# A change to a kernel

A Trainium2 kernel in raw Bass. Each change is traced through the code before it is run; then its result is given, and at the end why.

## The inputs

From the reference program:

~~~python
D_MODEL = 1024
BATCH = 1
SEQ = 256
DEPTH = 2
HEAD_DIM = 64
CHUNK = 64
FOX_HEADS = 4
FOX_BLOCK = 128
GLA_HEADS = 4
GLA_LOWRANK = 16
GLA_TAU = 16.0
RET_HEADS = 4
ROPE_THETA = 10000.0
SSD_HEADS = 8
SSD_GROUPS = 2
SSD_STATE = 64
SSD_CONV = 4
SSD_INNER = SSD_HEADS * HEAD_DIM
SSD_CONV_CH = SSD_INNER + 2 * SSD_GROUPS * SSD_STATE
FOX_W = FOX_HEADS * HEAD_DIM
GLA_W = GLA_HEADS * HEAD_DIM
RET_W = RET_HEADS * HEAD_DIM
N_BRANCH = 4
FFN_HIDDEN = ((8 * D_MODEL + 3 * 256 - 1) // (3 * 256)) * 256
NORM_EPS = 1e-6
IN_SPLITS = (FOX_W, FOX_W, FOX_W, FOX_HEADS,
             GLA_W, GLA_W, GLA_W, GLA_LOWRANK, GLA_W,
             RET_W, RET_W, RET_W, RET_W,
             SSD_INNER, SSD_CONV_CH, SSD_HEADS,
             N_BRANCH * D_MODEL)
N_IN = sum(IN_SPLITS)
N_BRANCHES = 4
BRANCH_WIDTH = D_MODEL // N_BRANCHES
MOBA_HEADS = 4
MOBA_HEAD_DIM = BRANCH_WIDTH // MOBA_HEADS
MOBA_BLOCK = 256
MOBA_TOPK = 3
Q_BLOCK = 128
CONV_WIDTH = 3
DIFF_HEADS = 4
def setup_inputs(seed=0):
    out = dict(first_inputs(seed))
    for name, value in second_inputs(seed + 1).items():
        if name != "x":
            out[name + "_2"] = value
    return out
def setup_inputs(seed=0):
    import zlib
    import numpy as np
    out = dict(_drawn_inputs(seed))
    spreads = {}
    factors = {'fox_qn': 3.825,
     'fox_kn': 5.695,
     'gla_norm': 2.858,
     'ret_norm': 2.851,
     'ssd_conv_b': 3.059,
     'diff_lambda_2': 2.89,
     'ssd_norm': 2.985,
     'diff_subln_g_2': 3.668,
     'pool_scale_2': 2.999,
     'ffn_norm_g_2': 2.861}
    for name, (base, spread) in spreads.items():
        noise = np.random.default_rng([zlib.crc32(name.encode()), seed]).standard_normal(out[name].shape)
        drawn = base * np.exp(spread * noise) if base else spread * noise
        out[name] = jnp.asarray(drawn.astype(out[name].dtype))
    for name, factor in factors.items():
        out[name] = (out[name] * factor).astype(out[name].dtype)
    return out
~~~

## The kernel

This version passes the check below. Parts that the changes do not touch are left out, as marked.

~~~python
import math
from contextlib import ExitStack
import numpy as np
import concourse.bass as bass
from concourse import mybir
F32 = mybir.dt.float32
F32R = mybir.dt.float32r
I32 = mybir.dt.int32
U32 = mybir.dt.uint32
ALU = mybir.AluOpType
ACT = mybir.ActivationFunctionType
AX = mybir.AxisListType.X
P = 128
D = 1024
S = 256
KT = D // P
NT = S // P
L1 = 2
# ... lines 19 to 22 left out
NE = 8
# ... lines 24 to 26 left out
RAW = 6
# ... lines 28 to 33 left out
W1SMALL = [(1540, 16), (768, 4), (4116, 8)]
# ... lines 35 to 37 left out
def constants():
    a = np.arange(P)
    j, t = a[:, None], a[None, :]
    parts = [
        ("triu", (j <= t) * 1.0),
        ("ones", np.ones((P, P))),
        ("after", (j > t) * 1.0),
        ("trimid", (j <= t) * 1.0 - (j <= 63) * 1.0),
        ("clamp", np.concatenate([(j <= t) * BIG, np.full((P, P), BIG), (j <= t) * BIG], 1)),
        ("negmask", (t > j) * NEG),
        ("rel", np.concatenate([np.where(t >= j, t - j, 1e30), P + t - j], 1)),
        ("flip", (j + t == P - 1) * 1.0),
        ("half", (j // 64 == np.arange(2)[None]) * 1.0),
        ("halfs", (j // 64 == np.arange(2)[None]) * 0.125),
        ("quarter", (j // 32 == np.arange(4)[None]) * 32 ** -0.5),
        ("experts", np.zeros((P, 1)) + np.arange(NE)[None]),
        ("countdown", np.zeros((P, 1)) + NE - np.arange(NE)[None]),
        ("slots", np.zeros((P, 1)) + np.arange(P)[None]),
        ("freq", np.zeros((P, 1)) + (np.float32(10000.0) ** (-np.arange(32, dtype=np.float32) / np.float32(32)))[None]),
    ]
    at = 0
    for name, m in parts:
        CST[name] = (at, m.shape[1])
        at += m.shape[1]
    return np.concatenate([m.astype(np.float32) for _, m in parts], 1)
def identity():
    return np.eye(P, dtype=np.float32)
def bias_buckets():
    d = 255 - np.arange(384)
    n = np.maximum(d, 0)
    nf = np.maximum(n, 16).astype(np.float32)
    large = 16 + (np.log(nf / np.float32(16)) / np.float32(math.log(8.0)) * np.float32(16)).astype(np.int32)
    bucket = np.where(n < 16, n, np.minimum(large, 31))
    return np.concatenate([(bucket[None] == np.arange(32)[:, None]) * 1.0, (d < 0)[None] * NEG], 0).astype(np.float32)
def pool_matrices():
    s, t = np.arange(S)[:, None], np.arange(S)[None]
    out = []
    for w in (2, 4, 8, 16):
        m = ((s <= t) & (s > t - w)) / np.minimum(t + 1, w) - (s == t)
# ... lines 77 to 82 stand in the diff
    6: [("fs0", [0]), ("fs1", [1])], 7: [("fs2", [2]), ("fs3", [3])],
    8: [("ft0", [0]), ("ft1", [1])], 9: [("ft2", [2]), ("ft3", [3])],
    10: [("fy", [0])], 11: [("gt", [1, 2, 3])],
# ... lines 86 to 97 left out
def program(nc, a, out, stop=99):
    ctx = ExitStack()
    with ctx:
        ctx.enter_context(nc.allow_non_contiguous_dma("small parameters"))
# ... lines 102 to 105 left out
        top = [base + (-base) % 64]
        def sb(name, shape, dtype=F32, at=None):
            size = int(np.prod(shape[1:])) * 4
            if at is None:
                at = top[0]
                top[0] += size + (-size) % 32
                assert top[0] <= base + room, (name, top[0] - base, room)
            return nc.alloc_sbuf_tensor_at(name, shape, dtype, offset=at)
        ring_at = top[0]
        raw = sb("raw", [P, RAW, 2048])
        lo = sb("w_lo", [P, RAW, 2048], F32R, at=ring_at)
# ... lines 117 to 120 left out
        u_at = top[0]
        u = sb("u", [P, NT, 4096])
        g_at = top[0]
# ... lines 124 to 132 left out
        hrow = sb("hrow", [P, NT, D], at=g_at)
        rope_t = sb("rope_t", [P, 3, NT, 8, 32], at=g_at + 8192)
        sq = sb("sq", [P, NT, 512], at=g_at + 16384)
        fgain = sb("fgain", [P, D], at=g_at + 16384)
        NC = max(v[0] + v[1] for v in CST.values())
        cst = sb("cst", [P, NC])
        def C(name, lo_=0, n=None):
# ... lines 140 to 156 stand in the diff
        gw2 = sb("gw2", [16, L1, 256])
        rot = sb("rot", [P, 2, NT, 32])
        narT = sb("narT", [28, S])
        z = sb("z", [P, NT, 268])
        dtv = sb("dtv", [P, NT, 8])
        E_at = top[0]
        E = sb("E", [P, 6, 256])
        zlog = sb("zlog", [P, NT, 268], at=E_at)
        tg = sb("tg", [P, NT, 256], at=g_at + 28672)
        ysq = sb("ysq", [P, NT, 256], at=g_at + 30720)
        ctanh = sb("ctanh", [P, 2, S], at=g_at + 14336)
# ... lines 168 to 172 left out
        kE_at = top[0]
# ... lines 174 to 176 left out
        type1_end = top[0]
        top[0] = type1_at
        router = sb("router", [P, KT, NE])
        router_hi = sb("router_hi", [P, KT, NE], F32R)
        router_lo = sb("router_lo", [P, KT, NE], F32R)
        wgrp = sb("wgrp", [64, L1, 4, 64])
        biasT = sb("biasT", [P, 8, S])
        poolw = sb("poolw", [P, 4, 384])
        p2_at = top[0]
# ... lines 186 to 189 left out
        type2_end = top[0]
        top[0] = max(type1_end, type2_end)
        ybT = sb("ybT", [P, 2, S], at=u_at + 4 * 2560)
        plT = sb("plT", [64, 4, S], at=u_at + 4 * 2560 + 2048)
        onehot = sb("onehot", [33, 384], at=g_at + 20480)
# ... lines 195 to 201 stand in the diff
        gate8 = sb("gate8", [P, NT, 8], at=u_at + 15360)
        m8 = sb("m8", [P, NT, 8], at=u_at + 15424)
        i8 = sb("i8", [P, NT, 8], U32, at=u_at + 15488)
# ... lines 205 to 214 left out
        moe_sq = sb("moe_sq", [P, NT, D], at=g_at + 20480)
        jobs_f = sb("jobs_f", [P, 4], at=u_at + 16384)
        jobs_i = sb("jobs_i", [P, 4], I32, at=u_at + 16448)
        if top[0] > base + room:
# ... lines 219 to 222 left out
        def sem(name):
            return ctx.enter_context(nc.semaphore(name))
        full = [sem(f"bank_full{i}") for i in range(8)]
        free = [sem(f"bank_free{i}") for i in range(8)]
        raw_full = [sem(f"raw_full{i}") for i in range(RAW)]
        hi_ready = sem("hi_ready")
        lo_ready = sem("lo_ready")
# ... lines 230 to 241 stand in the diff
        route_m, route_e = sem("route_max"), sem("route_exp")
        chosen_ready, routed = sem("chosen_ready"), sem("routed")
        router_rounded, router_split = sem("router_rounded"), sem("router_split")
        rows_gained = sem("rows_gained")
        pick_ready = sem("pick_ready")
        gather_hi = sem("gather_hi")
        moe_gain_in = sem("moe_gain_in")
        dve_link, act_link, pool_link = sem("vector_link"), sem("scalar_link"), sem("pool_link")
        STEPS = dict(z_abs=1, z_log=1, decay=1, fox_ss=1, fox_rstd=1, fox_qn=1, builds=12, fox_max=4,
# ... lines 251 to 255 left out
        T = {name: sem(name) for name in STEPS}
        def at(name, l, n=1):
# ... lines 258 to 268 left out
        for l in range(L1):
            phases += [("norm", l, "mix1"), ("mix1", l), ("norm", l, "ffn1"), ("ffn1", l)]
        for l in range(L1):
# ... lines 272 to 277 left out
        for k in phases:
            XREADY.append(last_x)
# ... lines 280 to 303 left out
            else:
                J = FFJ[k[0]]
                FFB[k] = ffb
                if k[0] == "moe":
                    claim((k, "logits"), X[0])
                    claim((k, "router"), X[0])
# ... lines 310 to 381 left out
        def _(sp):
            def slot(c, it=0, eo=0, per=0):
                if c >= RAW:
                    sp.wait_ge(w_used, c - RAW + 1 + 6 * it + per * eo)
                return c % RAW
            def columns(c, w, k0, runs):
                s = slot(c)
                dst = raw[:, s, :].rearrange("p (k n) -> p k n", k=4)
                src = w.rearrange("(k p) n -> p k n", p=P)[:, k0:k0 + 4]
                if len(runs) == 1:
                    (f, n), = runs
                    sp.dma_start(dst[:, 0:2], src[:, 0:2, f:f + n]).then_inc(raw_full[s], 16)
                    sp.dma_start(dst[:, 2:4], src[:, 2:4, f:f + n]).then_inc(raw_full[s], 16)
                else:
                    for i, (f, n) in enumerate(runs):
                        sp.dma_start(dst[:, :, 256 * i:256 * i + n], src[:, :, f:f + n]).then_inc(raw_full[s], 16)
            def rows(c, w, k0):
                s = slot(c)
                for i in range(2):
                    sp.dma_start(raw[:, s, 1024 * i:1024 * i + 1024],
                                 w[(k0 + i) * P:(k0 + i + 1) * P, :]).then_inc(raw_full[s], 16)
            def feed_forward(c0, J, wa, wb, wd, eo=0, per=0):
                va, vb = (w.rearrange("(k p) n -> p k n", p=P) for w in (wa, wb))
                def up(j, it, c, k0):
                    s = slot(c0 + c, it, eo, per)
                    dst = raw[:, s, :].rearrange("p (k n) -> p k n", k=4)
                    f = j * FB + it * (2 * FB)
                    sp.dma_start(dst[:, :, 0:FB], va[:, k0:k0 + 4, bass.ds(f, FB)]).then_inc(raw_full[s], 16)
                    sp.dma_start(dst[:, :, FB:2 * FB], vb[:, k0:k0 + 4, bass.ds(f, FB)]).then_inc(raw_full[s], 16)
                def down(j, it, c):
                    s = slot(c0 + c, it, eo, per)
                    for i in range(2):
                        f = j * FB + i * P + it * (2 * FB)
# ... lines 415 to 440 stand in the diff
                if k[0] == "norm":
                    continue
                c0, l = CH[k], k[1]
                if k[0] in ("mix1", "mix2"):
                    w, runs, ups, wo = ((a["w_in"][l], W1RUNS, [a["w_up_a"][l], a["w_up_b"][l], a["w_up_c"][l], a["w_up_d"][l]],
# ... lines 446 to 453 stand in the diff
                    for wu in ups:
                        for k0 in range(0, wu.shape[0] // P, 2):
                            rows(c0, wu, k0)
                            c0 += 1
                    for k0 in range(0, KT, 2):
# ... lines 459 to 464 left out
                else:
# ... lines 466 to 469 left out
                    with sp.Fori(0, NE) as e:
                        job(e, e)
                    sp.wait_ge(routed, 1)
                    nj = sp.value_load(jobs_i[0:1, MORE:MORE + 1], min_val=NE, max_val=NE + MORE)
                    with sp.If(nj > NE):
                        with sp.Fori(NE, nj) as e:
                            job(e, sp.value_load(jobs_i[0:1, bass.ds(e - NE, 1)], min_val=0, max_val=NE - 1))
                    for i in range(2):
                        s = slot(c0 + i, 0, nj, 3 * J)
                        for h in range(2):
                            sp.dma_start(raw[:, s, 1024 * h:1024 * h + 1024], wts[2][0, 0:P, :]).then_inc(raw_full[s], 16)
            for t in range(NT):
                sp.wait_ge(norm_h, NT * len([k for k in phases if k[0] == "moe"]) + t + 1)
                sp.dma_start(out[t * P:t * P + P, :], hrow[:, t, :]).then_inc(stored, 16)
            sp.wait_ge(stored, 16 * NT)
        @block.tensor
        def _(pe):
            mm = nc.tensor.matmul
            ident = ident_t[:, :]
            def tr(dst, src):
                return nc.tensor.transpose(dst, src, ident)
            def gemm_half(banks, c, k0, start, stop, it=0):
                s, h = c % RAW, c % HI
# ... lines 493 to 501 left out
            def gemm_rows(banks, c, lhs, first, final, it=0, by_half=False):
                s, h = c % RAW, c % HI
# ... lines 504 to 525 left out
            def transposes_to(key, b, srcs):
                pe.wait_ge(free[b], use(key, b))
                for i, src in enumerate(srcs):
                    last = tr(bank[b][:, i * P:(i + 1) * P], src)
# ... lines 530 to 552 left out
            def attend1(k, pos):
                l = k[1]
                if pos == 0:
                    b, key = X[0], (k, "narrow")
# ... lines 557 to 559 left out
                    for kt in range(KT):
                        mm(o, wsm_hi[:, kt, :], xhi[:, kt, :], start=kt == 0, stop=False)
                        mm(o, wsm_hi[:, kt, :], xlo[:, kt, :], start=False, stop=False)
                        last = mm(o, wsm_lo[:, l, kt, :], xhi[:, kt, :], start=False, stop=kt == KT - 1)
                    last.then_inc(full[b], 1)
                elif pos == 1:
                    pe.wait_ge(free[X[0]], ev((k, "narrow"), X[0]))
# ... lines 567 to 573 left out
                    for t in range(NT):
                        last = mm(bank[b][:, t * 256:t * 256 + 256], narT[0:16, t * P:t * P + P], gw2[0:16, l, :], start=True, stop=True)
                    last.then_inc(full[b], 1)
                elif pos == 4:
                    pe.wait_ge(T["fox_qn"], at("fox_qn", l))
# ... lines 579 to 588 left out
                elif pos in (6, 7):
                    for h in (0, 1) if pos == 6 else (2, 3):
# ... lines 591 to 601 left out
                        mm(o[:, P:2 * P], C("ones"), Bld[:, h, 0:P], start=False, stop=False)
# ... lines 603 to 682 left out
            def attend2(k, pos):
# ... lines 684 to 708 left out
                elif pos == 8:
                    gemm_waits(k, 3)
                    if l == 0:
                        pe.wait_ge(par2_loaded, 16 * NPAR2)
# ... lines 713 to 754 left out
            def mixer(k):
# ... lines 756 to 760 left out
                for pos in range(2 * nb):
                    n, half = divmod(pos, 2)
# ... lines 763 to 766 left out
                    gemm_half(banks, c0 + pos, 4 * half, half == 0, half == 1)
                    if pos == 0:
                        for i in (2, 3):
                            pe.wait_ge(free[X[i]], ev(("norm", l, k[0]), X[i]))
                        if k == phases[1]:
                            pe.wait_ge(cst_loaded, 16)
# ... lines 773 to 814 left out
                def merged_columns(half):
                    pe.wait_ge(T[name], at(name, l, 2 * half + 2))
                    for i in (2 * half, 2 * half + 1):
# ... lines 818 to 827 left out
            def feed_forward(k, J):
                c0 = CH[k]
                def up(j, it, c, half):
                    if j == 0:
                        for i in (2 * half, 2 * half + 1):
                            pe.wait_ge(free[X[i]], ev(("norm", k[1], k[0]), X[i]))
                    banks = [gbank(j, t) for t in range(NT)]
                    if half == 0:
                        for b in banks:
                            pe.wait_ge(free[b], use((k, "U", j), b) + 2 * it)
                    gemm_half(banks, c0 + c, 4 * half, half == 0, half == 1, it)
# ... lines 839 to 871 left out
            def expert_job(k, J, e):
                c0, per = CH[k], 3 * J
                def up(j, it, c, half):
                    b = j % 2
                    if half == 0:
                        pe.wait_ge(free[b], use((k, "U", j), b) + 2 * it + JU[b] * e)
                    if j == 0:
                        pe.wait_ge(free[2 + half], ev((k, "gather"), 2 + half) + JU[2 + half] * e)
                    s, h = (c0 + c) % RAW, (c0 + c) % HI
                    pe.wait_ge(lo_ready, c0 + c + 1 + 6 * it + per * e)
                    for m in range(4):
                        kt, w = 4 * half + m, slice(m * 512, m * 512 + 512)
                        mm(bank[b][:, :], xhi[:, kt, 0:P], hi[:, h, w], start=kt == 0, stop=False)
                        mm(bank[b][:, :], xlo[:, kt, 0:P], hi[:, h, w], start=False, stop=False)
                        last = mm(bank[b][:, :], xhi[:, kt, 0:P], lo[:, s, w], start=False, stop=kt == KT - 1)
# ... lines 887 to 899 left out
                def down(j, it, c):
# ... lines 901 to 904 left out
                    s, h = (c0 + c) % RAW, (c0 + c) % HI
# ... lines 906 to 917 left out
            for k, ready in zip(phases, XREADY):
# ... lines 919 to 924 left out
                else:
# ... lines 926 to 929 left out
                    for kt in range(KT):
# ... lines 931 to 933 left out
                        last = mm(o, router_lo[:, kt, :], xhi[:, kt, :], start=False, stop=kt == KT - 1)
                    last.then_inc(full[b], 1)
                    pe.wait_ge(free[b], use((k, "router"), b))
# ... lines 937 to 943 left out
                    for o, m in ((8, "triu"), (16, "ones")):
                        mm(bank[b][:, o:o + 8], C("ones"), chosen[:, 0, :], start=True, stop=False)
# ... lines 946 to 952 left out
        def _(act):
# ... lines 954 to 958 left out
            def go(dst, src, f, **kw):
                return nc.scalar.activation(dst, src, f, **kw)
            def conv(c, it=0, eo=0, per=0):
                if c >= END and not per:
                    return
                act.wait_ge(raw_full[c % RAW], 32 * (c // RAW + 1) + 32 * it + 32 * (per // RAW) * eo)
                if c >= HI:
                    act.wait_ge(w_used, c - HI + 1 + 6 * it + per * eo)
                go(hi[:, c % HI, :], raw[:, c % RAW, :], ACT.Copy).then_inc(hi_ready, 1)
            def rsqrt(dst, src, n, eps, done):
                link(go(dst, src, ACT.Ln, scale=1.0 / n, bias=eps))
                go(dst, dst, ACT.Exp, scale=-0.5).then_inc(done, 1)
            def norm(k, n, ready, before=lambda t: None):
# ... lines 972 to 986 left out
                    return
                if k[2] == "moe":
# ... lines 989 to 995 stand in the diff
                    for j in range(2):
# ... lines 997 to 1005 stand in the diff
                        act.wait_ge(narrow_loaded, 16 * NNARROW)
                    go(wsm_hi[:, :, :], wsm[:, k[1]], ACT.Copy).then_inc(narrow_rounded, 1)
            def gain_col(k, kt):
                l, f = k[1], k[2]
                return cols1[:, l, kt:kt + 1] if f == "mix1" else cols1[:, l, 8 + kt:9 + kt] if f == "ffn1" \
                    else cols2[:, l, kt:kt + 1] if f == "mix2" else cols2[:, l, 8 + kt:9 + kt]
            def softmax_exp(key, b, h, dst, max_sem, max_val):
                act.wait_ge(max_sem, max_val)
                go(dst[:, 0:P], bank[b][:, 0:P], ACT.Exp, bias=small[:, 16 + 2 * h:17 + 2 * h], accum_out=small[:, 32 + h:33 + h])
                go(dst[:, P:3 * P], bank[b][:, P:3 * P], ACT.Exp, bias=small[:, 17 + 2 * h:18 + 2 * h],
                   accum_out=small[:, 36 + h:37 + h]).then_inc(free[b], 1)
            def evac(key, b, dst, src, f=ACT.Copy, **kw):
                go(dst, src, f, **kw).then_inc(free[b], 1)
# ... lines 1019 to 1040 left out
            def work1(k, pos):
# ... lines 1042 to 1048 left out
                if pos == 0:
                    wait_full((k, "narrow"), X[0])
# ... lines 1051 to 1057 left out
                elif pos == 4:
                    wait_full((k, "fqk"), X[1])
                    evac(0, X[1], kT[:, :, :].rearrange("p a b -> p (a b)"), bank[X[1]][:, :], scale=cols1[:, l, 27:28])
                    wait_full((k, "fqk"), X[0])
                    for m in range(2):
                        last = go(qM[:, m].rearrange("p a b -> p (a b)"), bank[X[0]][:, :], ACT.Copy, scale=cols1[:, l, 58 + m:59 + m])
# ... lines 1064 to 1177 left out
            def mixer(k):
# ... lines 1179 to 1181 left out
                for pos in range(2 * nb):
                    conv(c0 + pos + 2)
# ... lines 1184 to 1186 left out
                yc = cols1[:, l, 16:26] if first else cols2[:, l, 17:25]
                for i in range(ny):
                    hi_tiles(k, "yT", i, "y_hi" if first else "y_hi_b", l, yc)
                for pos in range(2 * nb, 2 * nb + ny):
                    conv(c0 + pos + 2)
                for i in range(4):
                    hi_tiles(k, "mT", i, "m_hi" if first else "m_hi_b", l, None)
                for pos in range(2 * nb + ny, 2 * nb + ny + 4):
                    conv(c0 + pos + 2)
            def feed_forward(k, J):
                c0 = CH[k]
                def up_done(j, it, c):
                    conv(c0 + c + 2, it)
# ... lines 1200 to 1207 left out
                walk(act, J, lambda j, it, c: conv(c0 + c + 2, it), turn, up_done, lambda j, it, c: conv(c0 + c + 2, it))
# ... lines 1209 to 1213 left out
            def expert_job(k, J, e):
                c0, per = CH[k], 3 * J
                def up_done(j, it, c):
                    conv(c0 + c + 2, it, e, per)
# ... lines 1218 to 1223 left out
                walk(act, J, lambda j, it, c: conv(c0 + c + 2, it, e, per), turn, up_done,
                     lambda j, it, c: conv(c0 + c + 2, it, e, per), late=lambda: gathered(k, e + 1))
# ... lines 1226 to 1228 left out
            def setup():
                act.wait_ge(setup_v, 1)
                for i in range(2):
                    last = go(rot[:, i], ang[:, i], ACT.Sin)
                for l in range(L1):
# ... lines 1234 to 1257 stand in the diff
                    norm(k, n, ready)
                    n += 1
                elif k[0] in ("mix1", "mix2"):
# ... lines 1261 to 1283 left out
        def _(dve):
# ... lines 1285 to 1290 left out
            def conv(c, it=0, eo=0, per=0):
                if c >= END and not per:
                    return
                dve.wait_ge(hi_ready, c + 1 + 6 * it + per * eo)
                V.tensor_tensor(lo[:, c % RAW, :], raw[:, c % RAW, :], hi[:, c % HI, :].bitcast(F32),
                                ALU.subtract).then_inc(lo_ready, 1)
            def lo_tiles(b, hi_sem, hi_val, i, gain):
                dve.wait_ge(hi_sem, hi_val)
                for j in range(2):
                    kt = 2 * i + j
                    src = bank[b][:, j * 256:j * 256 + 256]
                    g = gain(kt)
                    last = V.scalar_tensor_tensor(out=xlo[:, kt, :], in0=src, scalar=g, in1=xhi[:, kt, :].bitcast(F32),
                                                  op0=ALU.mult, op1=ALU.subtract)
                last.then_inc(free[b], 1)
# ... lines 1306 to 1312 stand in the diff
                    for t in range(NT):
                        V.scalar_tensor_tensor(out=hrow[:, t, :], in0=x[:, t, :], scalar=nstat[:, 4 + t:5 + t], in1=fgain[:, :],
                                               op0=ALU.mult, op1=ALU.mult).then_inc(norm_h, 1)
                    return
                if f == "moe":
                    dve.wait_ge(router_rounded, 1)
                    V.tensor_tensor(router_lo[:, :, :], router[:, :, :], router_hi[:, :, :].bitcast(F32), ALU.subtract).then_inc(router_split, 1)
                col = (lambda kt: cols1[:, l, kt:kt + 1]) if f == "mix1" else (lambda kt: cols1[:, l, 8 + kt:9 + kt]) if f == "ffn1" \
# ... lines 1321 to 1329 stand in the diff
            def wait_full(key, b):
                dve.wait_ge(full[b], fl(key, b))
            def out_of(k, n):
# ... lines 1333 to 1340 left out
            def bc(ap, n):
                return ap.unsqueeze(3).to_broadcast([P, NT, ap.shape[2], n])
# ... lines 1343 to 1361 left out
            def convolve(k, i):
                l, b, key = k[1], X[2 if i < 2 else 1], (k, f"xt{i}")
                wait_full(key, b)
                cw = lambda tap, j: cols1[:, l, 28 + 6 * tap + j:29 + 6 * tap + j]
                src = [bank[b][:, j * 256:j * 256 + 256] for j in range(2)]
                for j in range(2):
                    last = V.tensor_scalar(E[:, 2 * i + j, :], src[j], cw(3, 2 * i + j), cols1[:, l, 52 + 2 * i + j:53 + 2 * i + j],
                                           ALU.mult, ALU.add)
                link(last)
                for sh in (1, 2, 3):
                    for j in range(2):
                        dst = E[:, 2 * i + j, sh:S]
                        last = V.scalar_tensor_tensor(out=dst, in0=src[j][:, 0:S - sh], scalar=cw(3 - sh, 2 * i + j), in1=dst,
# ... lines 1375 to 1380 left out
            def convolved(k, i):
# ... lines 1382 to 1385 left out
                if i == 2:
                    dve.wait_ge(T["xbc"], at("xbc", l, 3))
                    for g in range(2):
                        last = V.tensor_scalar(kT[:, g, :], E[:, 5, :], C("half", g, 1), None, ALU.mult)
                    last.then_inc(T["ssd_c"], 1)
            def clamp_to(dst, b, key, done=None):
                wait_full(key, b)
                V.tensor_tensor(dst, bank[b][:, 0:384], C("clamp"), ALU.min).then_inc(free[b], 1)
                dve.wait_ge(free[b], ev(key, b))
                r = V.scalar_tensor_tensor(out=dst, in0=C("clamp"), scalar=-1.0, in1=dst, op0=ALU.mult, op1=ALU.max)
# ... lines 1396 to 1398 left out
            def work1(k, pos):
# ... lines 1400 to 1403 left out
                elif pos == 2:
# ... lines 1405 to 1412 left out
                    for t in range(NT):
                        last = V.scalar_tensor_tensor(out=z[:, t, 256:268], in0=bank[X[1]][:, 28 * t + 16:28 * t + 28],
                                                      scalar=nstat[:, 4 + t:5 + t], in1=brow[:, l, :], op0=ALU.mult, op1=ALU.add)
# ... lines 1416 to 1419 left out
                elif pos == 3:
# ... lines 1421 to 1428 left out
                    V.scalar_tensor_tensor(out=z[:, :, 260:268], in0=dtv[:, :, :], scalar=-1.0,
                                           in1=heads8[:, l, 0:8].unsqueeze(1).to_broadcast([P, NT, 8]), op0=ALU.mult,
# ... lines 1431 to 1433 left out
                    V.tensor_tensor(q, q, bc(small[:, 0:16].rearrange("p (t h) -> p t h", t=2), HD), ALU.mult).then_inc(T["fox_qn"], 1)
# ... lines 1435 to 1514 left out
            def work2(k, pos):
# ... lines 1516 to 1527 left out
                elif pos == 6:
                    cw = lambda tap, j: conv2[:, l, 2 * tap + j:2 * tap + j + 1]
# ... lines 1530 to 1534 left out
                    for sh in (1, 2):
                        for j in range(2):
                            dst = ybT[:, j, sh:S]
                            last = V.scalar_tensor_tensor(out=dst, in0=bank[b][:, j * 256:j * 256 + S - sh], scalar=cw(2 - sh, j), in1=dst,
# ... lines 1539 to 1556 left out
                elif pos in (12, 17):
# ... lines 1558 to 1563 left out
                    for t in range(NT):
                        for i in (1, 3):
                            cc = 40 + 4 * t + i
                            last = V.tensor_scalar(small[:, cc:cc + 1], small[:, cc:cc + 1], lam[:, l, 2:3], None, ALU.mult)
                    link(last)
                    for i in range(2):
                        for t, s in ((0, slice(0, P)), (1, slice(P, 3 * P))):
                            cc = 40 + 4 * t + 2 * i + 1
                            last = V.tensor_scalar(P2m[:, 2 * i + 1, s], P2m[:, 2 * i + 1, s], small[:, cc:cc + 1], None, ALU.mult)
                        link(last)
                        for t, s in ((0, slice(0, P)), (1, slice(P, 3 * P))):
                            cc = 40 + 4 * t + 2 * i
                            last = V.scalar_tensor_tensor(out=P2m[:, 2 * i, s], in0=P2m[:, 2 * i, s], scalar=small[:, cc:cc + 1],
# ... lines 1577 to 1595 left out
            def mixer(k):
# ... lines 1597 to 1599 left out
                for pos in range(2 * nb):
                    conv(c0 + pos + 2)
# ... lines 1602 to 1608 left out
                yc = cols1[:, l, 16:26] if first else cols2[:, l, 17:25]
# ... lines 1610 to 1614 left out
                def share(br, banks, t, n):
                    b = banks[2 * t + n]
                    gg = gates[:, t, br * 1024 + n * 512:br * 1024 + n * 512 + 512]
                    dst = u[:, t, n * 512:n * 512 + 512] if br == 0 else gg
                    V.scalar_tensor_tensor(out=dst, in0=gg, scalar=1.0, in1=bank[b][:, :], op0=ALU.add, op1=ALU.mult).then_inc(free[b], 1)
                for br in range(4):
                    banks = (0, 1, 2, 3) if br % 2 == 0 else X
                    for j in range(2 if first and br == 3 else 1):
                        conv(c0 + pos + 2)
# ... lines 1624 to 1644 left out
                def split(half):
                    for i in (2 * half, 2 * half + 1):
# ... lines 1647 to 1655 left out
                for j in range(4):
                    conv(c0 + pos + 2)
# ... lines 1658 to 1667 left out
            def feed_forward(k, J):
                c0, f0 = CH[k], FFB[k]
                def up_done(j, it, c):
                    conv(c0 + c + 2, it)
# ... lines 1672 to 1682 left out
                walk(dve, J, lambda j, it, c: conv(c0 + c + 2, it), turn, up_done, lambda j, it, c: conv(c0 + c + 2, it))
# ... lines 1684 to 1709 left out
            def expert_job(k, J, e):
                c0, per, f0 = CH[k], 3 * J, FFB[k]
                def up_done(j, it, c):
                    conv(c0 + c + 2, it, e, per)
# ... lines 1714 to 1725 left out
                walk(dve, J, lambda j, it, c: conv(c0 + c + 2, it, e, per), turn, up_done,
                     lambda j, it, c: conv(c0 + c + 2, it, e, per), middle, lambda: gathered(k, e + 1))
            def route(k):
                b, key = X[0], (k, "router")
# ... lines 1730 to 1783 left out
                link(V.tensor_scalar(jobs_f[:, 0:MORE], jobs_f[:, 0:MORE], float(NE - 1), None, ALU.min))
                link(V.tensor_scalar_add(jobs_f[:, MORE:MORE + 1], jobs_f[:, MORE:MORE + 1], float(NE)))
                V.tensor_copy(jobs_i[:, :], jobs_f[:, :]).then_inc(routed, 1)
# ... lines 1787 to 1794 stand in the diff
                link(last)
                A, Kt_, R = ang[:, 0], ang[:, 2], ang[:, 3]
                link(V.tensor_scalar(Kt_, A, 1.0 / (2 * math.pi), 12582912.0, ALU.mult, ALU.add))
# ... lines 1798 to 1806 left out
                for l in range(L1):
                    for m in range(2):
                        V.tensor_scalar(cols1[:, l, 58 + m:59 + m], cols1[:, l, 26:27], C("halfs", m, 1), None, ALU.mult)
                    V.tensor_scalar(cols1[:, l, 22:26], cols1[:, l, 22:26], 0.5, None, ALU.mult)
                    V.tensor_scalar(cols1[:, l, 28:58], cols1[:, l, 28:58], 0.5, None, ALU.mult)
                    link(V.tensor_scalar(cols1[:, l, 18:21:2], cols1[:, l, 18:21:2], 0.5, None, ALU.mult))
                    last = V.tensor_copy(cols1[:, l, 19:22:2], cols1[:, l, 18:21:2])
                for i in range(2):
                    last = V.tensor_tensor(lam_in[:, :, 2 * i], lam_in[:, :, 2 * i], lam_in[:, :, 2 * i + 1], ALU.mult)
                for l in range(L1):
                    V.tensor_scalar(cols2[:, l, 23:24], cols2[:, l, 23:24], 1.0 - LAM_INIT[l], None, ALU.mult)
                    last = V.tensor_scalar(lam[:, l, 3:4], C("ones", 0, 1), LAM_INIT[l], None, ALU.mult)
                link(last)
                for l in range(L1):
                    V.tensor_copy(cols2[:, l, 24:25], cols2[:, l, 23:24])
                for i in range(2):
                    last = V.tensor_reduce(lam[:, :, i:i + 1], lam_in[:, :, 2 * i], AX, ALU.add)
                last.then_inc(setup_v, 1)
            def negative_lambda():
                link(V.tensor_tensor(lam[:, :, 2:3], lam[:, :, 1:2], lam[:, :, 0:1], ALU.subtract))
                link(V.tensor_tensor(lam[:, :, 2:3], lam[:, :, 2:3], lam[:, :, 3:4], ALU.subtract))
# ... lines 1828 to 1836 stand in the diff
                if k[0] == "norm":
                    norm(k, n)
                    n += 1
# ... lines 1840 to 1847 left out
                    scattered(k, nj)
            norm(("norm", 0, None), n)
        @block.gpsimd
# ... lines 1851 to 1875 stand in the diff
                last.then_inc(T["builds"], 1)
            def mix1(k):
                l, c0 = k[1], CH[k]
# ... lines 1879 to 1908 left out
                for r in range(2):
                    for t in range(NT):
                        xs = u[:, t, U1["xbc"] + 256 * r:U1["xbc"] + 256 * r + 256].rearrange("p (h d) -> p h d", d=HD)
                        last = G.tensor_tensor(qM[:, r, t, :].rearrange("p (h d) -> p h d", d=HD), xs,
                                               heads8[:, l, 8 + 4 * r:12 + 4 * r].unsqueeze(2).to_broadcast([P, 4, HD]), ALU.mult)
# ... lines 1914 to 1931 left out
            for k, ready in zip(phases, XREADY):
                if k[0] == "norm" and k[2] == "mix2" and k[1] == 0:
                    for b, v in ready:
# ... lines 1935 to 1944 stand in the diff
                    pool.wait_ge(moe_gain_in, 16)
                    for t in range(NT):
                        G.tensor_tensor(hrow[:, t, :], x[:, t, :], mgain[:, :], ALU.mult).then_inc(rows_gained, 1)
                elif k[0] == "norm" and k[2] == "mix1" and k[1] > 0:
                    for b, v in ready:
                        pool.wait_ge(free[b], v)
                    pool.dma_start(glab[:, :], a["gla_b"][k[1]].partition_broadcast(P)).then_inc(glab_loaded, 16)
# ... lines 1952 to 1954 left out
                elif k[0] == "mix2":
                    merge(k)
                    if k[1] == L1 - 1 and ("moe", k[1]) in phases:
                        pool.wait_ge(full[X[2]], fl((k, "dy1"), X[2]))
                        pool.dma_start(mgain[:, :], a["ffn_norm_g_2"][k[1]].partition_broadcast(P)).then_inc(moe_gain_in, 16)
            for b, v in last_x:
                pool.wait_ge(free[b], v)
            pool.dma_start(fgain[:, :], a["final_norm_g_2"].partition_broadcast(P)).then_inc(fgain_in, 16)
FFJ = {"ffn1": FH1 // FB, "ffn2": FH1 // FB, "moe": FH2 // FB}
LAM_INIT = [0.8 - 0.6 * math.exp(-0.3 * i) for i in range(L1)]
# ... lines 1965 to 1985 stand in the diff
    program(nc, a, out)
    r = run(nc, [{f"in_{name}": v for name, v in arrays.items()}], core_ids=[0])
    return r.results[0]["out"].reshape(1, S, D)
~~~

## The check

Each version is built for the chip and then run in the instruction-level simulator with its race detector on. The run must end, and the outputs must be finite and agree with the reference within bounds. A version can fail by a data race, a semaphore race, a deadlock, NaN or inf, wrong values, a read of memory that it has not written, or a refusal by the build. The simulator fills memory that was never written with NaN and refuses most reads of bytes that still belong to an earlier tile. The race detector takes semaphore waits and drains, with what follows from them, as order. Queue order serves between TensorE's matmuls and transposes, except in the row-tile case below; on another engine it does not order a compute instruction's write after an earlier compute instruction's read, whatever the distance. It also counts as data races, when nothing orders them, two engines on one PSUM bank and 32-partition quadrant, reads included; two matmuls from different row tiles of one tiling mode into one bank and quadrant; and two Pool instructions in which different Q7 cores both read or both write the same 16 partitions, the cores being counted from each operand's start partition. A wait on an engine's compute instruction covers its earlier compute instructions. Most reads of SBUF or PSUM bytes last written under another tensor's name are refused, padding included.

## Change 1, to the kernel above

~~~diff
--- before.py
+++ after.py
@@ -77,6 +77,40 @@
         out.append(np.concatenate([m[:P, :], m[P:, P:]], 1))
     return np.stack(out, 1).astype(np.float32)
 constants()
+PAR = {}
+def parameter_block(v):
+    def cols(m):
+        return m.reshape(L1, -1, P).transpose(2, 0, 1)
+    def twice(m):
+        return np.concatenate([m, m], 1).T[:, :, None]
+    def same(m):
+        return np.broadcast_to(m[None], (P,) + m.shape)
+    one = lambda n: np.ones((P, L1, n), np.float32)
+    none = lambda n: np.zeros((P, L1, n), np.float32)
+    taps = lambda m: np.concatenate([cols(m[:, w]) for w in range(m.shape[1])], 2)
+    half = lambda m: np.concatenate([twice(m), none(1)], 2)
+    parts = [
+        ("cols1", [cols(v["ln1"]), cols(v["ln2"]), one(2), half(v["gla_norm"]), half(v["ret_norm"]), cols(v["ssd_norm"]),
+                   twice(v["fox_qn"]), twice(v["fox_kn"]), taps(v["ssd_conv_w"]), cols(v["ssd_conv_b"]), none(2)]),
+        ("cols2", [cols(v["mix_norm_g_2"]), cols(v["ffn_norm_g_2"]), none(1), one(4), cols(v["pool_scale_2"]), half(v["diff_subln_g_2"])]),
+        ("heads8", [same(v["ssd_a_log"]), same(v["ssd_d"])]),
+        ("conv2", [taps(v["conv_w_2"])]),
+        ("brow", [same(v["fox_bf"]), same(v["ssd_dt_bias"])]),
+        ("lam_in", [same(v["diff_lambda_2"].reshape(L1, P))]),
+        ("posi", [v["positions"][0].reshape(NT, P).T.copy().view(np.float32)]),
+    ]
+    at, out = 0, []
+    for name, ms in parts:
+        m = np.concatenate(ms, ms[0].ndim - 1).reshape(P, -1)
+        m = np.concatenate([m, np.zeros((P, -m.shape[1] % 8), m.dtype)], 1)
+        PAR[name] = (at, m.shape[1])
+        at += m.shape[1]
+        out.append(m)
+    return np.ascontiguousarray(np.concatenate(out, 1).astype(np.float32))
+def narrow_block(v):
+    w = np.concatenate([v["w_in"][:, :, f:f + n] for f, n in W1SMALL], 2)
+    return np.ascontiguousarray(w.reshape(L1, KT, P, 28).transpose(2, 0, 1, 3).reshape(P, L1 * KT * 28))
+NPARF = sum(n + -n % 8 for n in (L1 * 60, L1 * 25, L1 * 16, L1 * 6, L1 * 12, L1 * 128, NT))
 G1 = {
     0: [("narrow", [0])], 1: [("nt", [1]), ("zg", [2])],
     4: [("fqk", [0, 1])], 5: [("cum", [2, 3])],
@@ -140,17 +174,20 @@
             at, w = CST[name]
             return cst[:, at + lo_:at + (w if n is None else lo_ + n)]
         ident_t = sb("ident_t", [P, P])
-        cols1 = sb("cols1", [P, L1, 60])
-        cols2 = sb("cols2", [P, L1, 25])
-        heads8 = sb("heads8", [P, L1, 16])
-        lam_in = sb("lam_in", [P, L1, 4, 32])
+        par_at = top[0]
+        par = sb("par", [P, NPARF])
+        cols1 = sb("cols1", [P, L1, 60], at=par_at + 4 * PAR["cols1"][0])
+        cols2 = sb("cols2", [P, L1, 25], at=par_at + 4 * PAR["cols2"][0])
+        heads8 = sb("heads8", [P, L1, 16], at=par_at + 4 * PAR["heads8"][0])
+        conv2 = sb("conv2", [P, L1, 6], at=par_at + 4 * PAR["conv2"][0])
+        brow = sb("brow", [P, L1, 12], at=par_at + 4 * PAR["brow"][0])
+        lam_in = sb("lam_in", [P, L1, 4, 32], at=par_at + 4 * PAR["lam_in"][0])
+        posi = sb("posi", [P, NT], I32, at=par_at + 4 * PAR["posi"][0])
         lam = sb("lam", [P, L1, 6])
         small = sb("small", [P, 64])
         epst = sb("epst", [P, 2])
-        conv2 = sb("conv2", [P, L1, 6])
         nstat = sb("nstat", [P, 8])
         type1_at = top[0]
-        brow = sb("brow", [P, L1, 12])
         nar_at = top[0]
         wsm = sb("wsm", [P, L1, KT, 28])
         wsm_lo = sb("wsm_lo", [P, L1, KT, 28], F32R, at=nar_at)
@@ -195,7 +232,6 @@
         tabT = sb("tabT", [8, 384], at=g_at + 22016)
         tab = sb("tab", [33, 8], at=g_at + 23552)
         ang = sb("ang", [P, 4, NT, 32], at=g_at + 24576)
-        posi = sb("posi", [P, NT], I32, at=g_at + 25600)
         posf = sb("posf", [P, NT], at=g_at + 25600 + 64)
         wsm_hi = sb("wsm_hi", [P, KT, 28], F32R, at=g_at + 26624)
         glab = sb("glab", [P, 256], at=g_at + 27648)
@@ -230,12 +266,11 @@
         w_used = sem("w_used")
         half_done = sem("half_done")
         x_loaded, cst_loaded, par_loaded = sem("x_loaded"), sem("cst_loaded"), sem("par_loaded")
-        par_sp_loaded = sem("par_sp_loaded")
         narrow_rounded, narrow_split, glab_loaded = sem("narrow_rounded"), sem("narrow_split"), sem("glab_loaded")
         ident_loaded, bias_loaded = sem("ident_loaded"), sem("bias_loaded")
         par2_loaded, rows_out, bias_in, fgain_in, stored = (sem(n) for n in
             ("par2_loaded", "bias_rows_out", "bias_in", "final_gain_in", "stored"))
-        gain1_loaded, narrow_loaded, tiles_set = sem("gain1_loaded"), sem("narrow_loaded"), sem("constant_tiles_set")
+        narrow_loaded, tiles_set = sem("narrow_loaded"), sem("constant_tiles_set")
         setup_v, setup_s = sem("setup_vector"), sem("setup_scalar")
         norm_rstd, norm_h, norm_hi = sem("norm_rstd"), sem("norm_rows"), sem("norm_hi")
         silu_done, ghi_done = sem("silu_done"), sem("gated_hi")
@@ -415,26 +450,6 @@
                         sp.dma_start(raw[:, s, 1024 * i:1024 * i + 1024], wd[bass.ds(f, P), :]).then_inc(raw_full[s], 16)
                 walk(sp, J, lambda j, it, c: up(j, it, c, 0), lambda j, it: None,
                      lambda j, it, c: up(j, it, c, 4), down)
-            def load(dst, src):
-                sp.dma_start(dst, src).then_inc(par_sp_loaded, 16)
-            def by_tile(name, dst, taps=False):
-                for l in range(L1):
-                    load(dst[:, l], a[name][l].rearrange("w (k p) -> p (w k)" if taps else "(k p) -> p k", p=P))
-            def parameters():
-                for name, cc in (("gla_norm", 18), ("ret_norm", 20)):
-                    for h in range(2):
-                        load(cols1[64 * h:64 * h + 64, :, cc], a[name].rearrange("l p -> p l"))
-                by_tile("ln2", cols1[:, :, 8:16])
-                by_tile("ssd_norm", cols1[:, :, 22:26])
-                by_tile("ssd_conv_w", cols1[:, :, 28:52], True)
-                by_tile("ssd_conv_b", cols1[:, :, 52:58])
-                by_tile("mix_norm_g_2", cols2[:, :, 0:8])
-                by_tile("ffn_norm_g_2", cols2[:, :, 8:16])
-                by_tile("conv_w_2", conv2[:, :, :], True)
-                by_tile("pool_scale_2", cols2[:, :, 21:23])
-                for h in range(2):
-                    load(cols2[64 * h:64 * h + 64, :, 23], a["diff_subln_g_2"].rearrange("l p -> p l"))
-                load(lam_in[:, :, :, :], a["diff_lambda_2"].partition_broadcast(P))
             for t in range(NT):
                 sp.dma_start(x[:, t, :], a["x"][0, t * P:t * P + P, :]).then_inc(x_loaded, 16)
             for k in phases:
@@ -446,8 +461,8 @@
                                          a["w_out"][l]) if k[0] == "mix1" else
                                         (a["w_in_2"][l], W2RUNS, [a["branch_proj_2"][l, i] for i in range(4)], a["w_out_2"][l]))
                     for n, run in enumerate(runs):
-                        if c0 == RAW:
-                            parameters()
+                        if c0 == 2:
+                            sp.dma_start(cst[:, :], a["cst"]).then_inc(cst_loaded, 16)
                         columns(c0, w, 0, run)
                         columns(c0 + 1, w, 4, run)
                         c0 += 2
@@ -989,7 +1004,7 @@
                     act.wait_ge(par2_loaded, 16 * NPAR2)
                     go(router_hi[:, :, :], router[:, :, :], ACT.Copy).then_inc(router_rounded, 1)
                 if n == 0:
-                    act.wait_ge(gain1_loaded, 16 * L1)
+                    act.wait_ge(par_loaded, 16)
                 for i in range(4):
                     b = X[i]
                     act.wait_ge(full[b], fl(k, b))
@@ -997,9 +1012,8 @@
                         kt = 2 * i + j
                         last = go(xhi[:, kt, :], bank[b][:, j * 256:j * 256 + 256], ACT.Copy, scale=gain_col(k, kt))
                     last.then_inc(norm_hi, 1)
-                if n == 0:
-                    conv(0)
-                    conv(1)
+                    if n == 0 and i % 2 == 1:
+                        conv(i // 2)
                 statistics()
                 if k[2] == "mix1":
                     if k[1] == 0:
@@ -1234,24 +1248,12 @@
                     go(heads8[:, l, 0:8], heads8[:, l, 0:8], ACT.Exp)
                 go(lam[:, :, 0:2], lam[:, :, 0:2], ACT.Exp).then_inc(setup_s, 1)
             eps1, eps2 = epst[:, 0:1], epst[:, 1:2]
-            def gain(dst, src):
-                act.dma_start(dst, src).then_inc(gain1_loaded, 16)
-            def narrow(dst, src):
-                act.dma_start(dst, src).then_inc(narrow_loaded, 16)
             act.dma_start(ident_t[:, :], a["ident"]).then_inc(ident_loaded, 16)
-            for l in range(L1):
-                gain(cols1[:, l, 0:8], a["ln1"][l].rearrange("(k p) -> p k", p=P))
+            act.dma_start(par[:, :], a["par"]).then_inc(par_loaded, 16)
+            act.dma_start(wsm[:, :, :, :].rearrange("p l k n -> p (l k n)"), a["narrow"]).then_inc(narrow_loaded, 16)
+            act.dma_start(gw2[0:16, :, :], a["gla_w2"].rearrange("l r n -> r l n")).then_inc(narrow_loaded, 16)
             act.wait_ge(tiles_set, 1)
             link(go(nstat[:, 0:1], epst[:, 0:1], ACT.Exp))
-            o = 0
-            for f, w in W1SMALL:
-                narrow(wsm[:, :, :, o:o + w].rearrange("p l k n -> p (l k) n"),
-                       a["w_in"].rearrange("l (k p) n -> p (l k) n", p=P)[:, :, f:f + w])
-                o += w
-            narrow(brow[:, :, 0:4], a["fox_bf"].partition_broadcast(P))
-            narrow(brow[:, :, 4:12], a["ssd_dt_bias"].partition_broadcast(P))
-            narrow(gw2[0:16, :, :], a["gla_w2"].rearrange("l r n -> r l n"))
-            act.dma_start(cst[:, :], a["cst"]).then_inc(cst_loaded, 16)
             n = 0
             for k, ready in zip(phases, XREADY):
                 if k[0] == "norm":
@@ -1306,7 +1308,7 @@
             def norm(k, n):
                 l, f = k[1], k[2]
                 if n == 0:
-                    dve.wait_ge(gain1_loaded, 16 * L1)
+                    dve.wait_ge(par_loaded, 16)
                 if f is None:
                     dve.wait_ge(norm_rstd, n + 1)
                     dve.wait_ge(fgain_in, 16)
@@ -1321,9 +1323,8 @@
                     else (lambda kt: cols2[:, l, kt:kt + 1]) if f == "mix2" else (lambda kt: cols2[:, l, 8 + kt:9 + kt])
                 for i in range(4):
                     lo_tiles(X[i], norm_hi, 4 * n + i + 1, i, col)
-                if n == 0:
-                    conv(0)
-                    conv(1)
+                    if n == 0 and i % 2 == 1:
+                        conv(i // 2)
                 if f == "mix1":
                     dve.wait_ge(narrow_rounded, l + 1)
                     V.tensor_tensor(wsm_lo[:, l], wsm[:, l], wsm_hi[:, :, :].bitcast(F32), ALU.subtract).then_inc(narrow_split, 1)
@@ -1787,8 +1788,6 @@
                 dve.wait_ge(routed, 1)
             def setup():
                 dve.wait_ge(cst_loaded, 16)
-                dve.wait_ge(par_loaded, 16 * NPAR_POOL)
-                dve.wait_ge(par_sp_loaded, 16 * NPAR_SP)
                 link(V.tensor_copy(posf[:, :], posi[:, :]))
                 for t in range(NT):
                     last = V.tensor_scalar(ang[:, 0, t, :], C("freq"), posf[:, t:t + 1], None, ALU.mult)
@@ -1828,9 +1827,7 @@
             for b in range(8):
                 V.memset(small[:, 56 + b:57 + b], 0.0).then_inc(free[b], 1)
             V.memset(epst[:, 0:1], 1e-6)
-            V.memset(epst[:, 1:2], 1e-5)
-            V.memset(cols1[:, :, 16:18], 1.0)
-            V.memset(cols2[:, :, 17:21], 1.0).then_inc(tiles_set, 1)
+            V.memset(epst[:, 1:2], 1e-5).then_inc(tiles_set, 1)
             dve.wait_ge(tiles_set, 1)
             n = 0
             for k in phases:
@@ -1851,25 +1848,16 @@
         def _(pool):
             G = nc.gpsimd
             links = [0]
-            loads = [0, 0]
             def link(ins):
                 links[0] += 1
                 ins.then_inc(pool_link, 1)
                 pool.wait_ge(pool_link, links[0])
-            def load(dst, src, second=False):
-                loads[second] += 1
-                pool.dma_start(dst, src).then_inc(par2_loaded if second else par_loaded, 16)
+            def load(dst, src):
+                pool.dma_start(dst, src).then_inc(par2_loaded, 16)
             pool.dma_start(onehot[:, :], a["onehot"]).then_inc(bias_loaded, 16)
             pool.dma_start(tab[0:32, :], a["bias_table_2"]).then_inc(bias_loaded, 16)
             pool.dma_start(tab[32:33, :], a["ones8"]).then_inc(bias_loaded, 16)
             pool.dma_start(glab[:, :], a["gla_b"][0].partition_broadcast(P)).then_inc(glab_loaded, 16)
-            load(posi[:, :], a["positions"][0].rearrange("(t p) -> p t", p=P))
-            load(heads8[:, :, 0:8], a["ssd_a_log"].partition_broadcast(P))
-            load(heads8[:, :, 8:16], a["ssd_d"].partition_broadcast(P))
-            for name, cc in (("fox_qn", 26), ("fox_kn", 27)):
-                for h in range(2):
-                    load(cols1[64 * h:64 * h + 64, :, cc], a[name].rearrange("l p -> p l"))
-            assert loads[0] == NPAR_POOL, loads
             def build(k, h, col, slot):
                 for j, (m, t) in enumerate((("after", 0), ("ones", 1), ("after", 1))):
                     last = G.tensor_scalar(Bld[:, slot, j * P:j * P + P], C(m), z[:, t, col:col + 1], None, ALU.mult)
@@ -1935,10 +1923,9 @@
                         pool.wait_ge(free[b], v)
                     pool.dma_start(biasT[:, :, :], bass.AP(scratch.tensor, 0, [[1, P], [384, 8], [1, S]])).then_inc(bias_in, 16)
                     for l in range(L1):
-                        load(wgrp[:, l], a["pool_w_2"][l].rearrange("g c d -> c g d"), True)
-                    load(router[:, :, :], a["moe_router_2"][0].rearrange("(k p) n -> p k n", p=P), True)
-                    load(poolw[:, :, :], a["poolw"], True)
-                    assert loads[1] == NPAR2, loads
+                        load(wgrp[:, l], a["pool_w_2"][l].rearrange("g c d -> c g d"))
+                    load(router[:, :, :], a["moe_router_2"][0].rearrange("(k p) n -> p k n", p=P))
+                    load(poolw[:, :, :], a["poolw"])
                 elif k[0] == "norm" and k[2] == "moe":
                     for b, v in ready:
                         pool.wait_ge(free[b], v)
@@ -1965,21 +1952,24 @@
 LOG_GAMMA = [float(np.log(np.float32(1.0) - np.float32(2.0) ** np.float32(-5.0 - h))) for h in range(RH)]
 TWO_PI_2 = float(np.float32(2 * math.pi - 6.28125))
 TWO_PI_3 = 2 * math.pi - 6.28125 - TWO_PI_2
-NPAR_POOL = 3 + 4
-NPAR_SP = 4 + 8 * L1 + 2 + 1
-NNARROW = 6
+NNARROW = 2
 NPAR2 = L1 + 2
 _INS = ["x", "positions", "ln1", "ln2", "w_in", "fox_bf", "fox_qn", "fox_kn", "gla_w2", "gla_b", "gla_norm", "ret_norm",
         "ssd_conv_w", "ssd_conv_b", "ssd_dt_bias", "ssd_a_log", "ssd_d", "ssd_norm", "w_up_a", "w_up_b", "w_up_c", "w_up_d",
         "w_out", "w_ffn_in", "w_ffn_out", "bias_table_2", "mix_norm_g_2", "w_in_2", "conv_w_2", "pool_w_2", "pool_scale_2",
         "diff_lambda_2", "diff_subln_g_2", "branch_proj_2", "w_out_2", "ffn_norm_g_2", "dense_w1_2", "dense_w3_2",
         "dense_w2_2", "moe_router_2", "moe_w1_2", "moe_w3_2", "moe_w2_2", "final_norm_g_2"]
+_PACKED = ["positions", "ln1", "ln2", "fox_bf", "fox_qn", "fox_kn", "gla_norm", "ret_norm", "ssd_conv_w", "ssd_conv_b", "ssd_dt_bias",
+           "ssd_a_log", "ssd_d", "ssd_norm", "mix_norm_g_2", "conv_w_2", "pool_scale_2", "diff_lambda_2", "diff_subln_g_2"]
 def kernel(**inputs):
     import concourse.bacc as bacc
     from concourse.bass_utils import run_bass_kernel_spmd as run
     nc = bacc.Bacc("TRN2", target_bir_lowering=False, num_devices=1)
     arrays = {name: np.ascontiguousarray(inputs[name]) for name in _INS}
     arrays.update(cst=constants(), ident=identity(), onehot=bias_buckets(), poolw=pool_matrices(), ones8=np.ones((1, 8), np.float32))
+    arrays.update(par=parameter_block(inputs), narrow=narrow_block(inputs))
+    for name in _PACKED:
+        del arrays[name]
     a = {name: nc.dram_tensor(f"in_{name}", v.shape, mybir.dt.from_np(v.dtype), kind="ExternalInput").ap()
          for name, v in arrays.items()}
     out = nc.dram_tensor("out", (S, D), F32, kind="ExternalOutput").ap()
~~~

### Trace

1. The hunks in order.
   - Hunk 1: host functions `parameter_block`, `narrow_block`, the table `PAR` and the total `NPARF`.
   - Hunk 2: new SBUF tensor `par` [P, NPARF]; `cols1`, `cols2`, `heads8`, `conv2`, `brow`, `lam_in`, `posi` become separate tensors allocated inside its bytes; `brow` leaves the type1 area.
   - Hunk 3: `posi` leaves `g_at + 25600`.
   - Hunk 4: semaphores `par_sp_loaded` and `gain1_loaded` go.
   - Hunk 5: SP `load`, `by_tile`, `parameters` go.
   - Hunk 6: the `cst` load moves to SP at `c0 == 2`.
   - Hunks 7 and 8: Activation's first norm waits `par_loaded` 16; `conv(0)`, `conv(1)` move into the tile loop.
   - Hunk 9: Activation issues `par`, `narrow`, `gw2`; `brow`, gain and `cst` loads go.
   - Hunks 10 and 11: the same wait and conv move on Vector.
   - Hunk 12: Vector's setup loses two parameter waits.
   - Hunk 13: memsets of `cols1[:, :, 16:18]` and `cols2[:, :, 17:21]` go; `tiles_set` rides on the `epst` memset.
   - Hunks 14 and 15: Pool loses its parameter loads; `load` now counts only `par2_loaded`.
   - Hunk 16: `NNARROW = 2`, new inputs `par` and `narrow`, packed inputs deleted.

2. Host layout: do the column positions match the old destinations? For `cols1`: ln1 0:8, ln2 8:16, ones 16:18, gla_norm 18 and zero 19, ret_norm 20 and zero 21, ssd_norm 22:26, fox_qn 26, fox_kn 27, taps 28:52 (4 taps of 768/128 = 6), bias 52:58, zeros 58:60. The total is 60. For `cols2`: 8 + 8 + 1 + 4 + 2 + 2 = 25, with ones at 17:21, pool_scale at 21:23 and diff_subln at 23. `heads8` is 8 + 8, `brow` 4 + 8, `conv2` 3 taps of 2 = 6, `lam_in` 128 per layer. Positions land as bits, `[t p] -> [p, t]`, and float32 to float32 keeps them. The values are in place.

3. Sizes: with L1 = 2 the widths are 120, 50 to 56, 32, 12 to 16, 24, 256, 2 to 8, so `PAR` ends at 512, and `NPARF` = 120 + 56 + 32 + 16 + 24 + 256 + 8 = 512. Each start is a multiple of 8 floats, so 32-byte aligned. The DMA `par[:, :]` from `a["par"]` is [128, 512] on both sides. `PAR` is filled by `parameter_block(inputs)`, which runs before `program(nc, a, out)`. The block takes 2048 bytes where the six old tensors took 480 + 224 + 128 + 1024 + 64 + 96 = 2016. Growth is small, so no space question arises.

4. Are any packed inputs still read by name? The removed loads in the printed lines cover all of `_PACKED`. `gla_w2`, `gla_b`, `pool_w_2` and `ffn_norm_g_2` are still used by the printed loads and stay in `arrays`. The old `narrow` pieces become `narrow_block`: reshape [L1, KT, P, 28], transposed to [P, L1, KT, 28], matching the flattened `wsm`. Waits on `16 * NNARROW` = 32 meet the two increments of 16.

5. `cst`: can its new place deadlock? SP runs `columns(0)`, `columns(1)` at n = 0, then at n = 1 has c0 = 2, issues `cst` and goes on. Chunks below `RAW` = 6 take no slot wait. PE needs `pe.wait_ge(cst_loaded, 16)` at position 0 of the first mixer, and nothing ahead of the `cst` issue waits on PE. `c0` equals 2 only there, as chunk numbers rise. No cycle.

6. Moved convs: at i = 1 Activation runs `conv(0)`, at i = 3 `conv(1)`. `conv(0)` waits `raw_full[0]` at 32, given by two SP DMAs, with `c >= HI` not entered for the first chunks unless HI is tiny (its line is left out). Vector runs its own `conv(0)` after its second `lo_tiles` and waits `hi_ready` 1, which Activation issues after its second tile pair. Vector's `lo_tiles` at i = 2 needs `norm_hi` 3, which Activation reaches after `conv(0)`, with no wait on Vector in the printed path. This closes without a cycle.

7. Order of parameters: Vector waits `par_loaded` 16 in norm n = 0, Activation likewise. A DMA's full 16 means the data has landed, as the Trainium skill's DMA page (DMA: Bandwidth & Descriptors) states. One DMA increments this semaphore, so no mixed count is possible. Vector's `setup` drops its waits; where it is called is left out, but it reads `posi` on an engine whose first norm waits on `par_loaded`. The Pool read of `heads8[:, l, 8 + 4 * r:...]` stands behind left-out waits, so nothing is claimed there. `tiles_set` on the last `epst` memset covers the earlier memset, and the deleted memsets are replaced by ones in the block.

8. Under which name are the parameter bytes written? The only write before the first norm is `act.dma_start(par[:, :], a["par"]).then_inc(par_loaded, 16)`, under `par`. The seven others come from `sb(..., at=par_at + 4 * PAR[...][0])`, and `sb` ends in `return nc.alloc_sbuf_tensor_at(name, shape, dtype, offset=at)`, so each is a tensor with its own name, not a slice of `par`. The only earlier writes to `cols1` and `cols2` by their own name were the two memsets, now removed.

9. Who reads first? After `act.wait_ge(par_loaded, 16)` comes `go(xhi[:, kt, :], bank[b]..., ACT.Copy, scale=gain_col(k, kt))`, and for mix1 `gain_col` returns `cols1[:, l, kt:kt + 1]`. With l = 0, kt = 0 it reads float 0 of the block on every partition, last written under `par`. The check refuses most reads of bytes last written under another tensor's name. Does something write `cols1` in between? The printed writes to `cols1` are in Vector's `setup`, which covers columns 58:60, 18:26 and 28:58 and never columns 0:16. No printed line writes columns 0:8 under `cols1`.

10. Does the rest of the kernel show such a crossing working? `lo` over `raw` is written by Vector as `lo` before PE reads `lo`, and `wsm_lo[:, l]` over `wsm[:, l]` likewise. Each printed overlay is written under the name it is read by. The same refusal awaits `V.tensor_copy(posf, posi)`, `heads8` in the `Exp`, `lam_in`, `brow` and `conv2`.

11. Weighing: values, counts, ordering and space close in steps 2 to 7. The read in step 9 happens on every schedule, in the first norm, before any later question can arise: bytes of `par` are read through `cols1`. The forecast is a refused read of memory that belongs to another tensor.

Verdict before the run: it reads memory that it has not written, or goes out of bounds (chance of passing: 14 in 100).

### Result

The version read memory that it had not written, or went out of bounds.

~~~text
RuntimeError: Attempt to read data for sbuf tensor cols1_72 (id: 30) accessed memory that's potentially conflicting with
  - par_71 (line 147, 
~~~

## Trying a fix

Steps 8 and 9 found it: `cols1_72`, id 30, is the tensor read, and `par_71` the conflicting one; the message breaks off after "line 147,". A repair can read under the name the DMA writes: all seven overlays become views of `par`, keeping the single load.

~~~diff
--- before.py
+++ after.py
@@ -175,13 +175,15 @@
             return cst[:, at + lo_:at + (w if n is None else lo_ + n)]
         ident_t = sb("ident_t", [P, P])
-        par_at = top[0]
         par = sb("par", [P, NPARF])
-        cols1 = sb("cols1", [P, L1, 60], at=par_at + 4 * PAR["cols1"][0])
-        cols2 = sb("cols2", [P, L1, 25], at=par_at + 4 * PAR["cols2"][0])
-        heads8 = sb("heads8", [P, L1, 16], at=par_at + 4 * PAR["heads8"][0])
-        conv2 = sb("conv2", [P, L1, 6], at=par_at + 4 * PAR["conv2"][0])
-        brow = sb("brow", [P, L1, 12], at=par_at + 4 * PAR["brow"][0])
-        lam_in = sb("lam_in", [P, L1, 4, 32], at=par_at + 4 * PAR["lam_in"][0])
-        posi = sb("posi", [P, NT], I32, at=par_at + 4 * PAR["posi"][0])
+        def par_view(name, w):
+            o = PAR[name][0]
+            return par[:, o:o + L1 * w].rearrange("p (l c) -> p l c", l=L1)
+        cols1 = par_view("cols1", 60)
+        cols2 = par_view("cols2", 25)
+        heads8 = par_view("heads8", 16)
+        conv2 = par_view("conv2", 6)
+        brow = par_view("brow", 12)
+        lam_in = par_view("lam_in", 128).rearrange("p l (g d) -> p l g d", g=4)
+        posi = par[:, PAR["posi"][0]:PAR["posi"][0] + NT].bitcast(I32)
         lam = sb("lam", [P, L1, 6])
         small = sb("small", [P, 64])
~~~

The DMA, the in-place updates and every read now go through `par`, so no name is crossed; offsets, the 512 columns and all semaphore counts stay. Views are sliced as `dst` already is in `columns`, and `bitcast` is used on `hi`. The remaining risks are a left-out use that needs a tensor rather than a view, and a second fault, likely in the moved loads or convs, that the early refusal hid. Passing is the likelier outcome. Chance of passing: 80 in 100.

The patched version passed the check.

The run confirms that `par` reads under one name pass this check; the patched version was not run on a chip. The patch only quiets the check: offsets, bytes and waits are those of the failing version, and the packed load stays, so nothing is given up. Views of `par` are not the only repair that reads under the name a DMA writes: seven DMAs, each into its own tensor, would do so too, but would give up the single load.

## Why change 1 failed

The deciding rule comes from the check: most reads of bytes last written under another tensor's name are refused, and the read of `cols1` here is one of them. Before the change, each parameter tensor was filled under its own name, by its own loads and, for the constant columns of `cols1` and `cols2`, by memsets. On a chip the failing code reads the intended bytes: the offsets coincide, and the wait for the full 16 means that the data has landed.

The trace in hindsight. Steps 8 and 9 decided it. In step 8, "The only earlier writes to `cols1` and `cols2` by their own name were the two memsets" is false, since the former kernel also wrote them by many DMAs, such as `gain(cols1[:, l, 0:8], ...)`. That does not touch the finding, since those loads are removed too. Step 7 left the place of `setup` and Pool's wait before `heads8` open, on left-out lines; the patched version has the same order and passed, which settles both for the simulator only. The counts 512, 2048 and 2016 recount correctly.

To carry over. For this check, keep each read to the name under which its bytes were last written, since most reads under another name are refused. When separate loads are packed into one DMA, views of the tensor that the DMA writes keep to this; another tensor at the same offset does so only for bytes that have since been written under its own name.
